# A change to a kernel

A Trainium2 kernel in raw Bass. Each change is traced through the code before it is run; then its result is given, and at the end why.

## The inputs

From the reference program:

~~~python
D_MODEL = 1024
BATCH = 1
SEQ = 512
DEPTH = 2
DEC_BATCH = 8
DEC_SEQ = 8
PAST_LEN = 1024
PAGE_SIZE = 128
LRU_WIDTH = 256
LRU_BLOCKS = 4
LRU_BW = LRU_WIDTH // LRU_BLOCKS
CONV_WIDTH = 4
LRU_C = 8.0
MLA_HEADS = 8
Q_RANK = 256
KV_RANK = 128
QK_NOPE = 64
QK_ROPE = 32
V_HEAD = 64
ROPE_THETA = 10000.0
Q_BLOCK = 128
GLA_HEADS = 4
GLA_DK = 32
GLA_DV = 64
GLA_GATE_RANK = 16
GLA_TAU = 16.0
GLA_CHUNK = 16
MLA_WIDTH = MLA_HEADS * V_HEAD
GLA_WIDTH = GLA_HEADS * GLA_DV
MIX_WIDTH = LRU_WIDTH + MLA_WIDTH + GLA_WIDTH
IN_SIZES = (LRU_WIDTH, LRU_WIDTH, Q_RANK, KV_RANK, QK_ROPE,
            GLA_HEADS * GLA_DK, GLA_HEADS * GLA_DK, GLA_WIDTH, GLA_GATE_RANK, GLA_WIDTH)
IN_COLS = sum(IN_SIZES)
N_GROUPS = 4
EXPERTS_PER_GROUP = 8
N_EXPERTS = N_GROUPS * EXPERTS_PER_GROUP
TOP_K = 2
D_EXPERT = 256
EPS = 1e-6
kernel_name = 'hymba_rglru_mla_gla_hmoe_step'
F32 = jnp.float32
~~~

The reference program's inputs, by name, type and shape:

~~~text
x_prompt: float32 [1, 512, 1024]
x_sample: float32 [8, 8, 1024]
cache_ckv: float32 [2, 80, 128, 128]
cache_kpe: float32 [2, 80, 128, 32]
page_table: int32 [8, 8]
state_conv: float32 [2, 8, 3, 256]
state_lru: float32 [2, 8, 256]
state_gla: float32 [2, 8, 4, 32, 64]
norm1_g: float32 [2, 1024]
w_in: float32 [2, 1024, 1712]
conv_w: float32 [2, 4, 256]
conv_b: float32 [2, 256]
lru_wa: float32 [2, 4, 64, 64]
lru_ba: float32 [2, 256]
lru_wi: float32 [2, 4, 64, 64]
lru_bi: float32 [2, 256]
lru_lambda: float32 [2, 256]
q_norm_g: float32 [2, 256]
w_uq: float32 [2, 256, 768]
kv_norm_g: float32 [2, 128]
w_uk: float32 [2, 128, 8, 64]
w_uv: float32 [2, 128, 8, 64]
gla_wa2: float32 [2, 16, 128]
gla_ba: float32 [2, 128]
gla_norm_g: float32 [2, 64]
out_norm_g: float32 [2, 1024]
w_out: float32 [2, 1024, 1024]
norm2_g: float32 [2, 1024]
router_wg: float32 [2, 1024, 4]
router_bg: float32 [2, 4]
router_we: float32 [2, 1024, 32]
router_be: float32 [2, 32]
w_gate: float32 [2, 32, 1024, 256]
w_up: float32 [2, 32, 1024, 256]
w_down: float32 [2, 32, 256, 1024]
final_norm_g: float32 [1024]
~~~

## The kernel

This version passes the check below. Parts that the changes do not touch are left out, as marked.

~~~python
from contextlib import ExitStack
import numpy as np
import concourse.bass as bass
from concourse import mybir
F32 = mybir.dt.float32
BF16 = mybir.dt.bfloat16
I32 = mybir.dt.int32
U32 = mybir.dt.uint32
ALU = mybir.AluOpType
ACT = mybir.ActivationFunctionType
AX_X = mybir.AxisListType.X
P = 128
DEPTH, D, SEQ, NB, NQ = 2, 1024, 512, 8, 8
NS = NB * NQ
T = SEQ + NS
TT = 5
KT = D // P
HALF = T // 2
PAGE, NPAGE = 128, 8
HEADS, NOPE, ROPE, VH = 8, 64, 32, 64
GH, GDK, GDV, CH = 4, 32, 64, 16
NCH = SEQ // CH
EXPERTS, GROUPS, EPG, DE = 32, 4, 8, 256
EPS = 1e-6
SCALE = float(NOPE + ROPE) ** -0.5
NEG = -1e30
RING = 6
SLOTS = 64
PER = T // SLOTS
EMPTY = 4096
MAXBLK = EXPERTS + (2 * T) // SLOTS
TABLE = MAXBLK + PER + 1
XE = 3 + SEQ
SEXT = NQ + 3
HE = SEQ + NB * (NQ + 1)
_o = np.cumsum([0, 256, 256, 256, 128, 32, 128, 128, 256, 16, 256])
X_LRU, Y_LRU, C_Q, C_KV, K_PE, G_Q, G_K, G_V, G_A, G_O = (int(v) for v in _o[:10])
ZT = 14
Z_X, Z_Y, Z_CQ, Z_CKV, Z_PE, Z_GQ, Z_GK, Z_GV, Z_GO = 0, 2, 4, 6, 7, 8, 9, 10, 12
Z_ORDER = [4, 5, 6, 7, 0, 1, 2, 3, 8, 9, 10, 11, 12, 13]
ATT_STEPS = HEADS * 4 + 4
STATE_STEPS = (0, 1, 2, 4, 6)
INTER_STEP = STATE_STEPS[-1] + 1
DP_STEPS = [INTER_STEP + 1 + d + d // 12 for d in range(CH)]
SAMPLE_AT = (14, 19, 24, 29)
EARLY_STEP = 30
ROWS_ORDER = (4, 0, 1, 2, 3)
MERGE_ORDER = (0, 1, 6, 7, 2, 3, 4, 5)
NORM_GROUPS = {0: (0, 2, 256), 2: (2, 4, 256), 1: (4, 8, 512)}
GN_STEP = DP_STEPS[-1] + 2
def rows_of(t):
    return P if t < TT - 1 else NS
C_ID, C_TRI, C_ONE, C_BLK, C_BM = 0, 128, 256, 384, 512
C_EVEN, C_ODD, C_IOTA, C_CM, C_QM, C_TOK, C_RST = 768, 1344, 1920, 2048, 2064, 2068, 2078
C_HALF = 2078 + T
C_PAIR = C_HALF + 1
C_SEL = C_PAIR + 36
C_END = C_SEL + P
M_CAUSAL, M_SAMPLE, M_ID = 0, 128, 384
M_END = 512
V_CW, V_CB, V_BA, V_BI, V_LAM, V_QN, V_KN, V_GB, V_GN, V_ON, V_SC, V_SL = (
    0, 8, 10, 12, 14, 16, 18, 19, 20, 21, 29, 77)
V_END = 93
def constants():
# ... lines 65 to 74 left out
    pos = np.concatenate([np.arange(SEQ), np.tile(PAGE * NPAGE + np.arange(NQ), NB)]).astype(np.float32)
# ... lines 76 to 102 left out
def attention_order(s):
    ahead, n = 2, HEADS * 4
    if s < n:
        yield ("s", s // 4, s % 4)
    if ahead <= s < n + ahead:
        yield ("pt", (s - ahead) // 4, (s - ahead) % 4)
    if s > ahead and (s - ahead) % 8 == 0:
        yield ("pv", (s - ahead) // 8 - 1)
        yield ("rs", (s - ahead) // 8 - 1)
def z_steps():
    for h in range(2):
        for m in Z_ORDER[:4]:
            yield m, h
    for m in Z_ORDER[4:]:
        for h in range(2):
            yield m, h
# ... lines 119 to 170 left out
def hybrid_step(nc, a, o):
# ... lines 172 to 175 left out
    with ExitStack() as ctx:
        def sb(name, shape, dt=F32):
            return ctx.enter_context(nc.sbuf_tensor(name, shape, dt))
        def sem(name):
            return ctx.enter_context(nc.semaphore(name))
# ... lines 181 to 200 left out
        bank = [ctx.enter_context(nc.psum_tensor(f"bank{b}", [P, 512], F32)) for b in range(8)]
        ident, tri, ones, blk64 = (cst[:, k:k + P] for k in (C_ID, C_TRI, C_ONE, C_BLK))
        turn_by = [cst[:, k:k + T] for k in (C_EVEN, C_ODD)]
        sel = cst[:, C_SEL:C_SEL + P]
        iota = cst[:, C_IOTA:C_IOTA + P]
        idb = mask[:, M_ID:M_ID + P]
        def cut(region, at, *dims):
            n = int(np.prod(dims))
            v = region[:, at:at + n]
            if len(dims) == 1:
                return v
            names = "abcd"[:len(dims)]
            return v.rearrange(f"p ({' '.join(names)}) -> p {' '.join(names)}",
                               **{k: d for k, d in zip(names, dims)})
# ... lines 215 to 221 left out
        wout = [cut(rg, 0, KT, 512), cut(ra, 0, KT, 512)]
        xT = cut(rb, 0, 4, 2, SLOTS)
        act1 = cut(rb, 1024, P)
        act2 = cut(rb, 1280, P)
        actT = cut(rb, 1536, 2, SLOTS)
        warm = cut(rb, 1800, 1)
        cq = cut(re, 0, 2, T)
# ... lines 229 to 270 left out
        kpg = cut(rg, 8192, 2, NPAGE, P)
        CKV, CKVT = slice(0, P), slice(P, 2 * P)
        sprob, sprob_new = cut(rg, 10240, 1024), cut(re, 2944, NS)
        spT, spT_new = cut(rg, 11264, 8, P), cut(re, 3008, P)
        osq = cut(rg, 4096, 8, T)
        ors = cut(re, 8960, 3, T)
        wgu_at = [(rg, 0), (rg, 6144), (re, 0), (re, 6144), (rf, 0), (ra, 512)]
        wdn_at = [(rg, 4096), (rg, 10240), (re, 4096), (re, 10240), (re, 12416), (rb, 2048)]
        wgu = [cut(r, at, KT, 512) for r, at in wgu_at]
        wdn = [cut(r, at, 2, D) for r, at in wdn_at]
        h_rows = nc.dram_tensor("h_rows", (T, D), F32).ap()
        h_halves = h_rows.rearrange("t (h d) -> (t h) d", h=2)
        y_rows = nc.dram_tensor("y_rows", (2 * T, D), F32).ap()
        y_halves = y_rows.rearrange("t (h d) -> (t h) d", h=2)
        full = [sem(f"bank{b}_full") for b in range(8)]
        read = [sem(f"bank{b}_read") for b in range(8)]
        names = """const_in mask_in mask_cast vec_in gain_in wq_in uk_in uv_in wlru_in wa2_in gstate_in router_in
            ctail_out lru_out ckv_out kpe_out gla_out xs_ready ssq_ready q_ready ckv_ready kpe_ready sq_ready
            pads_ready conv_ready lru_steps r_ready a_ready coef_ready la_ready cum_ready kd_ready qbd_ready
            gmsk_ready kt_ready diff_ready exp_ready w_ready gn_ready out_c max_ready rs_ready s_max s_sums
            merged osq_ready ors_ready route_ready sel_ready staged rows_turned xt_ready gu_done silu_done
            act_ready at_done actt_ready down_done y_ready combined ygat_used place_ready
            vector_steps scalar_steps final_ready table_ready slot_copied lru_saved lnexp tailsaved
            gelu gexp oacc_ready oacc_steps gsq out_b sel_exp sel_exp_done home_copied""".split()
        S = {n: sem(n) for n in names}
        win_in = [sem(f"win{k}_in") for k in range(4)]
        page_in = [sem(f"page{k}_in") for k in range(2)]
        kpage_in = [sem(f"kpage{k}_in") for k in range(2)]
        wout_in = [sem(f"wout{k}_in") for k in range(2)]
        gathered = [sem(f"gathered{k}") for k in range(2)]
        y_stored = [sem(f"y_stored{k}") for k in range(2)]
        wgu_in = [sem(f"wgu{k}_in") for k in range(RING)]
        wdn_in = [sem(f"wdn{k}_in") for k in range(RING)]
        block = ctx.enter_context(nc.Block())
        def begin(pe, L, key):
            b, n = place[key]
            if L * uses[b] + n > 0:
                pe.wait_ge(read[b], L * uses[b] + n)
            return bank[b]
        def done(ins, key):
            ins.then_inc(full[place[key][0]], 1)
        def take(eng, L, key):
            b, n = place[key]
            eng.wait_ge(full[b], L * uses[b] + n + 1)
            return bank[b]
        def give(ins, key):
            ins.then_inc(read[place[key][0]], 1)
        def after(eng, L, key):
            b, n = place[key]
            eng.wait_ge(read[b], L * uses[b] + n + 1)
        def steps(eng, name):
            count = [0]
            def link(ins):
                count[0] += 1
                ins.then_inc(S[name], 1)
                eng.wait_ge(S[name], count[0])
            return link
# ... lines 328 to 336 left out
        WUSES = [sum(1 for n in range(ZT) if n % 4 == k) for k in range(4)]
# ... lines 338 to 358 left out
        def xs_free(eng, n, t):
            if n < 2 * DEPTH and n % 2 == 0 and t >= 2:
                take(eng, n // 2, ("hn", t - 2, 1))
            if n % 2 == 1 and n > 1:
                eng.wait_ge(rows_out[t % 2], 16 * (n // 2) * (3 if t % 2 == 0 else 2))
            if n == 2 * DEPTH and t >= 2:
                eng.wait_ge(y_out[t % 2], 16 * (t // 2))
        def tiles(n):
            return ROWS_ORDER if n % 2 == 1 else range(TT)
        def turn(n, t):
            return TT * n + (ROWS_ORDER.index(t) if n % 2 == 1 else t) + 1
        def turned(kind, t, g):
            r = rows_of(t)
            if kind == "hn":
                return hT[:, 4 * g:4 * g + 4, t * P:t * P + r]
            at = t * P if t < 3 else (t - 3) * P
            return hmT[t // 3][:, 4 * g:4 * g + 4, at:at + r]
        def normed(n, t):
            return xs2[t] if n % 2 == 1 else xs[:, t % 2, :]
        def x_done(eng, n, t):
            if n % 2 == 1:
                if t == TT - 1:
                    after(eng, n // 2, ("wos",))
                else:
                    after(eng, n // 2, ("wo", 0, t))
                    after(eng, n // 2, ("wo", 1, t))
            elif n > 0:
                eng.wait_ge(S["combined"], TT * (n // 2 - 1) + t + 1)
        def block_counts(eng):
            even = eng.value_load(blocks[0:1, 66:67], min_val=0, max_val=DEPTH * (MAXBLK + 1))
            pairs = (eng.value_load(blocks[0:1, 65:66], min_val=EXPERTS, max_val=MAXBLK) + 1) >> 1
            return even, pairs
        def key_rows(eng, copy, L, p):
            bk, key = take(eng, L, ("kn", p)), ("kn", p)
            copy(kt[0:NOPE, 2 * p, :], bk[0:NOPE, :])
            give(copy(kt[NOPE:P, 2 * p + 1, :], bk[NOPE:P, :]), key)
        @block.sync
        def _(sp):
# ... lines 397 to 405 left out
            def load_gain(n, row):
                if n > 0:
                    sp.wait_ge(S["xs_ready"], TT * n)
                sp.dma_start(gain, row.to_broadcast([P, D])).then_inc(S["gain_in"], 16)
            for L in range(DEPTH):
                if L > 0:
                    sp.wait_ge(S["combined"], TT * (L - 1) + 1)
                sp.dma_start(vec[:, :], a["vecs"][L]).then_inc(S["vec_in"], 16)
                for n, m in enumerate(Z_ORDER):
# ... lines 415 to 421 left out
                    if n == 3:
                        if L > 0:
                            sp.wait_ge(S["combined"], TT * L)
                        sp.dma_start(cut(re, 1152, 2048), a["wq"][L]).then_inc(S["wq_in"], 16)
                        sp.dma_start(wlru[:, :], a["wlru"][L]).then_inc(S["wlru_in"], 16)
# ... lines 427 to 454 left out
                def expert_weights(e, pieces):
                    w = a["w_moe"][L, e] if isinstance(e, int) else \
                        a["w_moe"][L, bass.ds(e, 1)].rearrange("a c p n -> (a c) p n")
                    return w[pieces].rearrange("c p n -> p c n")
                def load_gate_up(e, s):
                    region, at = wgu_at[s]
                    sp.dma_start(cut(region, at, 4, 1024), expert_weights(e, slice(0, 4))).then_inc(wgu_in[s], 16)
                def load_down(e, s):
                    region, at = wdn_at[s]
                    sp.dma_start(cut(region, at, 2, 1024), expert_weights(e, slice(4, 6))).then_inc(wdn_in[s], 16)
# ... lines 465 to 488 left out
                def reload_slot(g, s):
                    over = sp.value_load(blocks[0:1, bass.ds(g * RING + (33 + s - RING + 1), 1)],
                                         min_val=1, max_val=MAXBLK)
                    sp.wait_ge(S["down_done"], over + done_before + L)
                    load_gate_up(g * RING + s, s)
                    load_down(g * RING + s, s)
# ... lines 495 to 522 left out
        def _(pool):
# ... lines 524 to 526 left out
            for L in range(DEPTH):
                if L > 0:
                    pool.wait_ge(S["combined"], TT * L)
                pool.wait_ge(S["vec_in"], 16 * (L + 1))
                nc.gpsimd.memset(xext[:, :, 0:3], 0.0)
# ... lines 532 to 613 left out
                def pause(cell):
                    nc.gpsimd.tensor_tensor(sm[0:1, cell:cell + 1], cst[0:1, 0:1], cst[0:1, 0:1], ALU.mult)
                def next_slots(k, block):
                    nc.gpsimd.tensor_copy(slot_now[k][:, :], slots[:, block]).then_inc(S["slot_copied"], 1)
                def gather_rows(k):
                    nc.gpsimd.indirect_dma_start(
                        xg[k], None, h_halves, bass.IndirectOffsetOnAxis(ap=slot_now[k][:, 0:1], axis=0),
                        bounds_check=2 * T - 1, oob_is_err=False) \
                        .then_inc(gathered[k], 16)
                def scatter_rows(k):
                    nc.gpsimd.indirect_dma_start(
                        y_halves, bass.IndirectOffsetOnAxis(ap=home_now[k][:, 0:1], axis=0), ysb[k], None,
                        bounds_check=4 * T - 1, oob_is_err=False) \
                        .then_inc(y_stored[k], 16)
# ... lines 628 to 637 left out
                with pool.Fori(0, pairs) as p:
                    for k in range(2):
# ... lines 640 to 645 left out
                        gather_rows(k)
                        pool.wait_ge(S["y_ready"], even + n + L + 2)
                        pause(213)
                        nc.gpsimd.tensor_copy(home_now[k][:, :], homes[:, bass.ds(n, 1)]) \
# ... lines 650 to 660 left out
        def _(act):
            link = steps(act, "scalar_steps")
            copy, fn = nc.scalar.copy, nc.scalar.activation
            def half_out(L, kind, t, g=0):
                bk, r = take(act, L, (kind, t, g)), rows_of(t)
                give(copy(turned(kind, t, g),
                          bk[:, :].rearrange("p (k n) -> p k n", k=4)[:, :, 0:r]), (kind, t, g))
            def norm_sums(n):
                junk = cut(rb, 0, D) if n % 2 == 1 else cut(rg, 0, D)
                for t in tiles(n):
                    r = rows_of(t)
                    if n == 0:
                        act.wait_ge(x_in[t], 16)
                    x_done(act, n, t)
                    link(fn(junk[:r, :], x[:r, t, :], ACT.Square, accum_out=sm[:r, t:t + 1]))
                    fn(sm[:r, 5 + t:6 + t], sm[:r, t:t + 1], ACT.Sqrt, scale=1.0 / D, bias=eps_col[:r]) \
                        .then_inc(S["ssq_ready"], 1)
                    if n % 2 == 0 and n < 2 * DEPTH and t >= 1:
                        half_out(n // 2, "hn", t - 1)
                        half_out(n // 2, "hn", t - 1, 1)
                    if n % 2 == 1 and t < 3:
                        half_out(n // 2, "hm", ROWS_ORDER[t])
                    if n % 2 == 1 and t == 2:
                        half_out(n // 2, "hm", 2)
            def rstds(L, *what):
                for key, dst, n, signal in what:
                    bk = take(act, L, key)
                    give(fn(dst, bk[:, 0:HALF], ACT.Ln, scale=1.0 / n, bias=eps_col), key)
                for key, dst, n, signal in what:
                    after(act, L, key)
                    fn(dst, dst, ACT.Exp, scale=-0.5).then_inc(S[signal], 1)
            xc, R, I, C, H = lru
            def gates(L, t):
                for k, dst in ((0, R), (1, I)):
                    bk = take(act, L, ("gate", t, k))
                    give(fn(dst[:, 0:SEQ], bk[:, :], ACT.Tanh, scale=0.5,
                            bias=sm[:, 22 + 2 * k + t:23 + 2 * k + t]), ("gate", t, k))
                bk = take(act, L, ("gate", t, 2))
                for k, dst in ((0, R), (1, I)):
                    last = fn(dst[:, SEQ:].rearrange("p (b c) -> p b c", c=NQ + 1)[:, :, 1:],
                              bk[:, k * NS:(k + 1) * NS].rearrange("p (b q) -> p b q", q=NQ), ACT.Tanh,
                              scale=0.5, bias=sm[:, 22 + 2 * k + t:23 + 2 * k + t])
                give(last, ("gate", t, 2))
            def decay(L, t):
                act.wait_ge(S["r_ready"], 4 * L + 2 * t + 1)
                link(fn(C, R, ACT.Tanh))
                fn(R, R, ACT.Exp).then_inc(S["a_ready"], 1)
            def input_scale(L, t):
                act.wait_ge(S["r_ready"], 4 * L + 2 * t + 2)
                fn(C, C, ACT.Sqrt).then_inc(S["a_ready"], 1)
            def gelu(L, t):
                act.wait_ge(S["gelu"], 4 * L + 2 * t + 1)
                fn(I[:, 0:T], yl[:, t, :], ACT.Square).then_inc(S["a_ready"], 1)
                act.wait_ge(S["gelu"], 4 * L + 2 * t + 2)
                fn(I[:, 0:T], I[:, 0:T], ACT.Tanh, scale=0.7978845608028654).then_inc(S["a_ready"], 1)
            act.wait_ge(S["final_ready"], 1)
            for L in range(DEPTH):
# ... lines 718 to 781 left out
                def decays(d):
                    act.wait_ge(S["diff_ready"], CH * L + d + 1)
                    n = NCH * (CH - d)
                    last = fn(gdiff[:, d % 2, 0:n], gdiff[:, d % 2, 0:n], ACT.Exp)
                    if d < NQ:
                        n = NB * (NQ - d)
                        last = fn(gdiff[:, d % 2, SEQ:SEQ + n], gdiff[:, d % 2, SEQ:SEQ + n], ACT.Exp)
                    last.then_inc(S["exp_ready"], 1)
                def sample_exp(p):
                    act.wait_ge(S["s_max"], 4 * L + p + 1)
                    for k, dst in enumerate((sprob[:, 0:512], sprob[:, 512:1024], sprob_new)):
                        bk = take(act, L, ("ss", p, k))
                        give(fn(dst, bk[:, 0:512 if k < 2 else NS], ACT.Exp, bias=sm[:, 84:85],
                                accum_out=sm[:, 85 + k:86 + k]), ("ss", p, k))
                def probabilities_out(p):
                    for k in range(3):
                        bk = take(act, L, ("sp", p, k))
                        if k < 2:
                            give(copy(spT[:, 4 * k:4 * k + 4, :], bk[:, :].rearrange("p (j q) -> p j q", j=4)),
                                 ("sp", p, k))
                        else:
                            give(copy(spT_new[:NS, :], bk[:NS, 0:P]), ("sp", p, k))
                def sample_out(p):
                    bk = take(act, L, ("svt", p))
                    give(copy(qas[:, 2 * p:2 * p + 2, :], bk[:, 0:P].rearrange("p (b c) -> p b c", b=2)), ("svt", p))
                def squares(slots):
                    for n in slots:
                        fn(osq[:, n, :], merged[MERGE_ORDER[n]], ACT.Square).then_inc(S["osq_ready"], 1)
                def group_rstds(*groups):
                    rstds(L, *[(("osum", g, h), ors[:, g, cols], NORM_GROUPS[g][2], "ors_ready")
                               for g in groups for h, cols in enumerate(halves)])
                for s in range(ATT_STEPS):
# ... lines 814 to 824 left out
                    if 0 <= w < 4 * HEADS:
                        hd, i = w // 4, w % 4
                        key = ("pt", hd, i)
                        bk = take(act, L, key)
                        give(copy(pT[hd % 3][:, i * (i + 1) // 2:(i + 1) * (i + 2) // 2, :],
                                  bk[:, 0:(i + 1) * P].rearrange("p (k q) -> p k q", q=P)), key)
                    if s < 4 * HEADS:
# ... lines 832 to 836 left out
                    if s < 4:
                        bk = take(act, L, ("v", s))
                        give(copy(vt[:, s, :], bk[:, :]), ("v", s))
                    if s == 1:
                        for e in range(2):
                            bk = take(act, L, ("qa", e))
                            give(copy(qas[:, :, :].rearrange("p b (h e q) -> p e h b q", e=2, q=NQ)[:, e],
                                      bk[:, 0:4 * NS].rearrange("p (h b q) -> p h b q", b=NB, q=NQ)), ("qa", e))
                        bk = take(act, L, ("ctok",))
                        give(copy(ctok[:NS, :], bk[:NS, 0:P]), ("ctok",))
                        for e in range(2):
                            bk = take(act, L, ("qp", e))
                            give(copy(qp[:, :, :].rearrange("p b (h e q) -> p e h b q", e=2, q=NQ)[:, e],
                                      bk[:, 0:4 * NS].rearrange("p (h b q) -> p h b q", b=NB, q=NQ)), ("qp", e))
                    if s >= 10 and (s - 2) % 8 == 0:
                        p = (s - 2) // 8 - 1
                        bk = take(act, L, ("rs", p))
                        if p > 0:
                            after(act, L, ("pv", p - 1))
                        give(copy(spread, bk[:, :]), ("rs", p))
                    for p, at in enumerate(SAMPLE_AT):
                        if s == at + 1:
# ... lines 859 to 875 left out
                squares(range(4, 8))
                group_rstds(1)
                norm_sums(2 * L + 1)
                bk = take(act, L, ("lt", 0))
                give(copy(lgT[:, 0:3 * P], bk[:, 0:3 * P]), ("lt", 0))
                half_out(L, "hm", 3)
                bk = take(act, L, ("lt", 1))
                give(copy(lgT[:, 3 * P:T], bk[:, 0:P + NS]), ("lt", 1))
                act.wait_ge(S["sel_exp"], L + 1)
                fn(r_diff, r_diff, ACT.Exp).then_inc(S["sel_exp_done"], 1)
                act.wait_ge(S["route_ready"], L + 1)
                def rows_transposed(n):
                    act.wait_ge(S["rows_turned"], n)
                    copy(xT, bank[0][:, :].rearrange("p (k h n) -> p k h n", k=4, h=2)).then_inc(S["xt_ready"], 1)
                done_before = act.value_load(blocks[0:1, 99:100], min_val=0, max_val=DEPTH * MAXBLK)
                rows_transposed(done_before + 2 * L + 1)
                fn(warm, eps_col, ACT.Silu)
                even, pairs = block_counts(act)
                with act.Fori(0, pairs * 2) as n:
                    act.wait_ge(S["gu_done"], done_before + n + L + 1)
                    fn(act1, bank[2][:, 0:P], ACT.Silu).then_inc(S["silu_done"], 1)
                    rows_transposed(done_before + n + 2 * L + 2)
            norm_sums(2 * DEPTH)
        @block.vector
        def _(dve):
            V = nc.vector
            link = steps(dve, "vector_steps")
            def norm_rows(n, tiles):
                dve.wait_ge(S["gain_in"], 16 * (n + 1))
                for t in tiles:
                    r = rows_of(t)
                    xs_free(dve, n, t)
                    dve.wait_ge(S["ssq_ready"], turn(n, t))
                    link(V.reciprocal(sm[:r, 5 + t:6 + t], sm[:r, 5 + t:6 + t]))
                    V.scalar_tensor_tensor(normed(n, t)[:r, :], x[:r, t, :], sm[:r, 5 + t:6 + t], gain[:r, :],
                                           ALU.mult, ALU.mult).then_inc(S["xs_ready"], 1)
            link(V.memset(sm[:, :], 0.0))
            V.memset(eps_col, EPS).then_inc(S["final_ready"], 1)
            dve.wait_ge(S["final_ready"], 1)
            dve.wait_ge(S["const_in"], 16)
            for L in range(DEPTH):
                if L == 0:
                    norm_rows(0, range(TT))
# ... lines 919 to 963 left out
                def log_decay(t):
                    dve.wait_ge(S["conv_ready"], 2 * L + t + 1)
                    for k in range(3):
                        after(dve, L, ("gate", t, k))
                    V.tensor_scalar(R, R, 1.0, c1[:, t:t + 1], ALU.add, ALU.mult).then_inc(S["r_ready"], 1)
                    link(V.scalar_tensor_tensor(I, I, 1.0, xc, ALU.add, ALU.mult))
                def one_less(t):
                    dve.wait_ge(S["a_ready"], 8 * L + 4 * t + 1)
                    link(V.tensor_scalar(H, C, -1.0, 1.0, ALU.mult, ALU.add))
                    link(V.reciprocal(H, H))
                    V.scalar_tensor_tensor(C, C, -2.0, H, ALU.mult, ALU.mult).then_inc(S["r_ready"], 1)
                def scan(t):
                    dve.wait_ge(S["a_ready"], 8 * L + 4 * t + 2)
                    link(V.scalar_tensor_tensor(C, C, 0.5, I, ALU.mult, ALU.mult))
                    V.memset(seqs(R)[:, :, 0], 0.0)
                    V.tensor_copy(seqs(C)[:, :, 0], vec[:, V_SL + NB * t:V_SL + NB * (t + 1)]) \
                        .then_inc(S["gelu"], 1)
                    dve.wait_ge(S["gelu"], 4 * L + 2 * t + 1)
                    link(V.tensor_tensor_scan(H, R, C, 0.0, ALU.mult, ALU.add))
                    if L > 0 and t == 0:
                        dve.wait_ge(S["lru_out"], 16 * L)
                    V.tensor_copy(sm[:, 110 + 9 * t:111 + 9 * t], H[:, SEQ - 1:SEQ])
                    V.tensor_copy(sm[:, 111 + 9 * t:119 + 9 * t], seqs(H)[:, :, NQ]).then_inc(S["lru_saved"], 1)
# ... lines 987 to 1101 left out
                def inter_out(g):
                    bk, key = take(dve, L, ("inter", g)), ("inter", g)
                    n, at = (256, 256 * g) if g < 2 else (NS, SEQ)
                    give(V.tensor_copy(oacc[:, :, at:at + n], bk[:, 0:2 * n].rearrange("p (j n) -> p j n", j=2)), key)
                    after(dve, L, key)
                def chunked(v, n, at, k):
                    size, part = (CH, v[:, 0:SEQ]) if k == 0 else (NQ, v[:, SEQ:T])
                    return part.rearrange("p (c n) -> p c n", n=size)[:, :, at:at + n]
                def packed(v, n, k):
                    return (v[:, 0:NCH * n] if k == 0 else v[:, SEQ:SEQ + NB * n]) \
                        .rearrange("p (c n) -> p c n", n=n)
# ... lines 1113 to 1157 left out
                def sample_max(p):
                    for k, n in enumerate((512, 512, NS)):
                        bk = take(dve, L, ("ss", p, k))
                        ins = V.tensor_reduce(sm[:, 80 + k:81 + k], bk[:, 0:n], AX_X, ALU.max)
                    link(ins)
                    V.tensor_reduce(sm[:, 84:85], sm[:, 80:83], AX_X, ALU.max, negate=True).then_inc(S["s_max"], 1)
                def sample_divide(p):
                    for k in range(3):
                        after(dve, L, ("ss", p, k))
                    link(V.tensor_reduce(sm[:, 88:89], sm[:, 85:88], AX_X, ALU.add))
                    V.reciprocal(sm[:, 89:90], sm[:, 88:89]).then_inc(S["s_sums"], 1)
                def sample_rows(p):
                    bk = take(dve, L, ("sv", p))
                    dve.wait_ge(S["s_sums"], 4 * L + p + 1)
                    give(V.tensor_scalar(svs[:, p % 2, :], bk[:, 0:P], sm[:, 89:90], None, ALU.mult), ("sv", p))
                def normed_groups(slots, ready):
                    dve.wait_ge(S["ors_ready"], 6 * L + ready)
                    for n in slots:
                        k, g = MERGE_ORDER[n], (0, 0, 2, 2, 1, 1, 1, 1)[n]
                        V.scalar_tensor_tensor(merged[k], merged[k], vec[:, V_ON + k:V_ON + k + 1], ors[:, g, :],
                                               ALU.mult, ALU.mult).then_inc(S["merged"], 1)
# ... lines 1179 to 1231 left out
                def add_rows(n, t):
                    key = ("wo", n, t)
                    bk, half = take(dve, L, key), x[:, t, 512 * n:512 * n + 512]
                    give(V.tensor_tensor(half, half, bk[:, :], ALU.add), key)
                def half_out(t):
                    bk, r = take(dve, L, ("hm", t, 1)), rows_of(t)
                    give(V.tensor_copy(turned("hm", t, 1), bk[:, :].rearrange("p (k n) -> p k n", k=4)[:, :, 0:r]),
                         ("hm", t, 1))
# ... lines 1240 to 1304 left out
                r_cnt = r_tot[:, TT - 1, :]
                link(V.tensor_scalar(r_nb, r_cnt, float(SLOTS), 1.0, ALU.is_gt, ALU.add))
                for k in range(2, PER):
                    link(V.scalar_tensor_tensor(r_nb, r_cnt, float(k * SLOTS), r_nb, ALU.is_gt, ALU.add))
                link(V.tensor_tensor_scan(r_tab[:, 34:66], ones[:, 0:EXPERTS], r_nb, 0.0, ALU.mult, ALU.add))
                V.tensor_copy(r_tab[:, 0:32], r_nb)
                link(V.tensor_scalar(r_tab[:, 66:99], r_tab[:, 33:66], sm[:, 190:191], None, ALU.add))
                link(V.tensor_copy(r_tab[:, 99:100], sm[:, 191:192]))
                if L > 0:
                    dve.wait_ge(S["combined"], TT * L)
                V.tensor_copy(blocks[0:1, 0:100], r_tab[0:1, 0:100]).then_inc(S["route_ready"], 1)
                link(V.tensor_tensor(sm[:, 191:192], sm[:, 191:192], r_tab[:, 65:66], ALU.add))
                link(V.tensor_scalar(r_pairs, iota[:, 0:32], 2.0, r_tab[:, 65:66], ALU.mult, ALU.is_lt))
                link(V.tensor_reduce(sm[:, 192:193], r_pairs, AX_X, ALU.add))
                link(V.scalar_tensor_tensor(sm[:, 190:191], sm[:, 192:193], 2.0, sm[:, 190:191], ALU.mult, ALU.add))
                link(V.tensor_scalar(r_hi, r_rank, float(SLOTS), None, ALU.is_ge))
                for k in range(2, PER):
                    link(V.scalar_tensor_tensor(r_hi, r_rank, float(k * SLOTS), r_hi, ALU.is_ge, ALU.add))
                link(V.scalar_tensor_tensor(r_rank, r_hi, -float(SLOTS), r_rank, ALU.mult, ALU.add))
                link(V.tensor_tensor(r_hi, r_hi, r_tab[:, 33:65].unsqueeze(1).to_broadcast([P, TT, EXPERTS]), ALU.add))
                for src, dst in ((r_hi, r_h2), (r_rank, r_l2)):
# ... lines 1326 to 1329 left out
                for n in range(2 * TT):
                    V.tensor_scalar(r_lo1[:, n, :].rearrange("p (h s) -> p h s", h=2),
                                    iota[:, 0:SLOTS].unsqueeze(1).to_broadcast([P, 2, SLOTS]),
                                    r_l2[:, n:n + 1], None, ALU.is_equal)
                    V.tensor_scalar(r_hi1[:, n, :], iota[:, 0:TABLE], r_h2[:, n:n + 1],
                                    cst[:, C_TOK + n:C_TOK + n + 1], ALU.is_equal, ALU.mult) \
                        .then_inc(S["place_ready"], 1)
                dve.wait_ge(S["sel_exp_done"], L + 1)
                link(V.tensor_reduce(r_sum, r_diff[:, :, 0:GROUPS], AX_X, ALU.add))
# ... lines 1339 to 1342 left out
                bk = take(dve, L, ("table",))
                give(V.tensor_scalar(r_home, bk[:, 0:TABLE], 2.0, cst[:, C_HALF:C_HALF + 1], ALU.mult, ALU.add),
                     ("table",))
                after(dve, L, ("table",))
                link(V.tensor_scalar(r_second, r_home, 2.0 * T, -2.0 * T, ALU.is_ge, ALU.mult))
                V.tensor_tensor(slots[:, :], r_home, r_second, ALU.add).then_inc(S["table_ready"], 1)
                link(V.tensor_copy(homes[:, :], r_home))
                V.memset(sm[:, 204:205], 0.0).then_inc(S["y_ready"], 1)
                dve.wait_ge(S["route_ready"], L + 1)
                done_before = dve.value_load(blocks[0:1, 99:100], min_val=0, max_val=DEPTH * MAXBLK)
                even, pairs = block_counts(dve)
                def stage(k, landed, n):
                    dve.wait_ge(gathered[k], ((even >> 1) + landed + 2 * L) * 16)
                    dve.wait_ge(S["rows_turned"], done_before + n + 2 * L)
                    V.tensor_copy(rows_now, xg[k]).then_inc(S["staged"], 1)
                def block_pair(p):
                    for k in range(2):
                        n = p * 2 + k
                        dve.wait_ge(S["silu_done"], even + n + 1)
                        V.tensor_tensor(act2, act1, bank[2][:, P:2 * P], ALU.mult).then_inc(S["act_ready"], 1)
                        dve.wait_ge(S["at_done"], done_before + n + L + 1)
                        V.tensor_copy(actT, bank[4][:, 0:P].rearrange("p (h n) -> p h n", h=2)) \
                            .then_inc(S["actt_ready"], 1)
                        stage(k, p + 2, n + 2)
                        dve.wait_ge(S["down_done"], done_before + n + L + 1)
                        if not isinstance(p, int):
                            dve.wait_ge(y_stored[k], ((even >> 1) + p) * 16)
                        V.tensor_copy(ysb[k], bank[5][:, :]).then_inc(S["y_ready"], 1)
                if L > 0:
                    dve.wait_ge(S["rows_turned"], done_before + 2 * L)
                dve.wait_ge(gathered[0], ((even >> 1) + 2 * L + 1) * 16)
                V.tensor_copy(rows_now, xg[0]).then_inc(S["staged"], 1)
                stage(1, 1, 1)
                block_pair(0)
                with dve.Fori(1, pairs) as p:
                    block_pair(p)
                for n in range(2 * TT):
                    t, k = n // 2, n % 2
                    r = rows_of(t)
                    dve.wait_ge(ygat_in[n], 16 * (L + 1))
                    if k == 1:
                        dve.wait_ge(S["ygat_used"], 2 * TT * L + n)
                    ins = V.scalar_tensor_tensor(x[:r, t, :], ygat[:r, n, :], sm[:r, 100 + 5 * k + t:101 + 5 * k + t],
                                                 x[:r, t, :], ALU.mult, ALU.add)
                    ins.then_inc(S["ygat_used"], 1)
                    if k == 1:
                        dve.wait_ge(S["ygat_used"], 2 * TT * L + n + 1)
                        V.memset(sm[:, 205:206], 0.0).then_inc(S["combined"], 1)
                        if t > 0:
                            norm_rows(2 * L + 2, (t - 1,))
                norm_rows(2 * L + 2, (TT - 1,))
        @block.tensor
        def _(pe):
            mm, tr = nc.tensor.matmul, nc.tensor.transpose
            pe.wait_ge(S["const_in"], 16)
            pe.wait_ge(S["mask_cast"], 1)
            def transpose_rows(L, kind, n, tiles):
                for t in tiles:
                    r = rows_of(t)
                    pe.wait_ge(S["xs_ready"], turn(n, t))
                    for g in range(2):
                        bk = begin(pe, L, (kind, t, g))
                        for k in range(4):
                            ins = tr(bk[:, k * P:k * P + r], normed(n, t)[:r, (4 * g + k) * P:(4 * g + k + 1) * P],
                                     ident[:r, :r])
                        done(ins, (kind, t, g))
            for L in range(DEPTH):
# ... lines 1410 to 1413 left out
                def gate_products(t):
# ... lines 1415 to 1417 left out
                    for k in range(2):
                        bk = begin(pe, L, ("gate", t, k))
                        done(mm(bk[:, :], wlru[:, (2 * k + t) * P:(2 * k + t + 1) * P], lru[0][:, 0:SEQ],
                                start=True, stop=True), ("gate", t, k))
                    bk = begin(pe, L, ("gate", t, 2))
                    for k in range(2):
                        ins = mm(bk[:, k * NS:(k + 1) * NS], wlru[:, (2 * k + t) * P:(2 * k + t + 1) * P], xcs,
                                 start=True, stop=True)
                    done(ins, ("gate", t, 2))
                for m, h in z_steps():
# ... lines 1428 to 1443 left out
                    if m == Z_X + 1:
                        pe.wait_ge(S["sq_ready"], 6 * (L + 1))
                        for h, cols in enumerate(halves):
                            bk = begin(pe, L, ("qsum", h))
                            mm(bk[:, 0:HALF], ones, sq[:, 0, cols], start=True, stop=False)
                            done(mm(bk[:, 0:HALF], ones, sq[:, 1, cols], start=False, stop=True), ("qsum", h))
                        for h, cols in enumerate(halves):
                            bk = begin(pe, L, ("kvsum", h))
                            done(mm(bk[:, 0:HALF], ones, sq[:, 2, cols], start=True, stop=True), ("kvsum", h))
                        for h, cols in enumerate(halves):
                            after(pe, L, ("z", Z_PE, h))
                            bk = begin(pe, L, ("kr", h))
                            done(mm(bk[:, 0:HALF], sel[0:2 * ROPE, :], kpeT[0:2 * ROPE, cols], start=True, stop=True),
                                 ("kr", h))
                        gate_products(0)
                    if m == Z_Y + 1:
# ... lines 1460 to 1471 left out
                        for h, cols in enumerate(halves):
                            bk = begin(pe, L, ("alpha", h))
                            done(mm(bk[:, 0:HALF], wa2[64:80, :], gaT[64:80, cols], start=True, stop=True), ("alpha", h))
                        pe.wait_ge(S["uk_in"], 32 * (L + 1))
                        for p in range(4):
                            bk = begin(pe, L, ("kn", p))
                            done(mm(bk[:, :], uk[:, p * P:(p + 1) * P], ckvT[:, 0:SEQ], start=True, stop=True), ("kn", p))
                    if m == Z_GV + 1:
                        for n in range(3):
# ... lines 1481 to 1498 left out
                def state_products(t):
                    r = rows_of(t)
                    bk = begin(pe, L, ("delta", t))
                    pe.wait_ge(S["gmsk_ready"], 4 * TT * L + 4 * t + 4)
                    for h in range(GH):
                        ins = mm(bk[32 * h:32 * h + 32, :], ktok[:r, t, 32 * h:32 * h + 32],
                                 gmsk[(4 * t + h) % 8][:r, :], start=True, stop=True)
                    done(ins, ("delta", t))
# ... lines 1507 to 1534 left out
                def gla_norm_sums():
                    pe.wait_ge(S["gsq"], L + 1)
                    for j in range(2):
                        for h, cols in enumerate(halves):
                            bk = begin(pe, L, ("gnorm", j, h))
                            done(mm(bk[:, 0:HALF], blk64, gtmp[:, j, cols], start=True, stop=True), ("gnorm", j, h))
# ... lines 1541 to 1583 left out
                def sample_turn(p):
                    after(pe, L, ("sv", p))
                    bk = begin(pe, L, ("svt", p))
                    done(tr(bk[:, 0:P], svs[:, p % 2, :], ident), ("svt", p))
                def value_rows(t):
                    bk = begin(pe, L, ("v", t))
                    done(mm(bk[:, :], ckvT[:, t * P:(t + 1) * P], uv, start=True, stop=True), ("v", t))
# ... lines 1591 to 1607 left out
                def group_sums(g):
                    n0, n1, _ = NORM_GROUPS[g]
                    pe.wait_ge(S["osq_ready"], 8 * L + n1)
                    for h, cols in enumerate(halves):
                        bk = begin(pe, L, ("osum", g, h))
                        for n in range(n0, n1):
                            ins = mm(bk[:, 0:HALF], ones, osq[:, n, cols], start=n == n0, stop=n == n1 - 1)
                        done(ins, ("osum", g, h))
# ... lines 1616 to 1686 left out
                for hd in range(HEADS):
                    ins = mm(bk[64 * (hd % 2):64 * (hd % 2) + 64, NS * (hd // 2):NS * (hd // 2 + 1)],
                             uv[:, hd * VH:(hd + 1) * VH], qas[:, :, NQ * hd:NQ * (hd + 1)], start=True, stop=True)
                done(ins, ("uvs",))
                def out_products(bk, n, t, slots):
                    r = rows_of(t)
                    for i in slots:
                        k = MERGE_ORDER[i]
                        if n == 0 and t == 0:
                            pe.wait_ge(S["merged"], 8 * L + i + 1)
                        ins = mm(bk[:r, :], merged[k][:, t * P:t * P + r], wout[n][:, k, :],
                                 start=i == 0, stop=i == 7)
                    return ins
                def router_products(part):
                    n = 3 * P if part == 0 else P + NS
                    bk = begin(pe, L, ("lt", part))
                    for k in range(KT):
                        at = 64 * (k % 2)
                        ins = mm(bk[at:at + 64, 0:n], wrt[:, 64 * k:64 * k + 64], hmT[part][:, k, :],
                                 start=k < 2, stop=k >= KT - 2)
                    done(ins, ("lt", part))
# ... lines 1708 to 1743 left out
                for part in range(2):
                    after(pe, L, ("lt", part))
                    for t in range(3 * part, min(3 * part + 3, TT)):
                        r = rows_of(t)
                        ins = mm(logits[:r, 36 * t:36 * t + 36], lgT[:, t * P:t * P + r],
                                 cst[:, C_PAIR:C_PAIR + 36], start=True, stop=True)
                done(ins, ("logits",))
                pe.wait_ge(S["sel_ready"], L + 1)
                bk = begin(pe, L, ("rank",))
                for at, weights in ((0, tri), (TT * EXPERTS, ones)):
                    mm(bk[:, at:at + 128], weights, r_any[:, 0:4, :], start=True, stop=True)
                    ins = mm(bk[:, at + 128:at + 160], weights[:NS, :], r_any[:NS, 4, :], start=True, stop=True)
                done(ins, ("rank",))
                bk = begin(pe, L, ("table",))
                for n in range(2 * TT):
                    r = rows_of(n // 2)
                    pe.wait_ge(S["place_ready"], 2 * TT * L + n + 1)
                    ins = mm(bk[:, 0:TABLE], r_lo1[:r, n, :], r_hi1[:r, n, :], start=n == 0, stop=n == 2 * TT - 1)
                done(ins, ("table",))
                after(pe, L, ("table",))
                pe.wait_ge(S["route_ready"], L + 1)
                def rows_transpose(n):
                    pe.wait_ge(S["staged"], n)
                    for k in range(4):
                        ins = tr(bank[0][:, k * P:(k + 1) * P], rows_now[:, k * P:(k + 1) * P], ident)
                    ins.then_inc(S["rows_turned"], 1)
                even = pe.value_load(blocks[0:1, 66:67], min_val=0, max_val=DEPTH * (MAXBLK + 1))
                rows_transpose(even + 2 * L + 1)
                def expert(g, s):
                    loads = L * (EXPERTS // RING + (s < EXPERTS % RING)) + 1
                    count = pe.value_load(blocks[0:1, bass.ds(g * RING + s, 1)], min_val=1, max_val=PER)
                    ever = pe.value_load(blocks[0:1, bass.ds(g * RING + (66 + s), 1)], min_val=0,
                                         max_val=DEPTH * (MAXBLK + 1))
                    with pe.Fori(0, count) as c:
                        pe.wait_ge(wgu_in[s], (g + loads) * 16)
                        pe.wait_ge(S["xt_ready"], ever + c + L + 1)
                        for k in range(KT):
                            for h in range(2):
                                ins = mm(bank[2][SLOTS * h:SLOTS * (h + 1), 0:DE], xT[:, k % 4, k // 4, :],
                                         wgu[s][:, k, h * DE:(h + 1) * DE], start=k == 0, stop=k == KT - 1)
                        ins.then_inc(S["gu_done"], 1)
                        rows_transpose(ever + c + 2 * L + 2)
                        pe.wait_ge(S["act_ready"], ever + c + 1)
                        tr(bank[4][:, 0:P], act2, ident).then_inc(S["at_done"], 1)
                        pe.wait_ge(S["actt_ready"], ever + c + 1)
                        pe.wait_ge(S["y_ready"], ever + c + L + 1)
                        pe.wait_ge(wdn_in[s], (g + loads) * 16)
                        for k in range(2):
                            for n in range(2):
                                ins = mm(bank[5][SLOTS * n:SLOTS * (n + 1), :], actT[:, k, :],
                                         wdn[s][:, k, 512 * n:512 * n + 512], start=k == 0, stop=k == 1)
                        ins.then_inc(S["down_done"], 1)
                with pe.Fori(0, EXPERTS // RING) as g:
                    for s in range(RING):
                        expert(g, s)
                for s in range(EXPERTS % RING):
                    expert(EXPERTS // RING, s)
                here = pe.value_load(blocks[0:1, 65:66], min_val=EXPERTS, max_val=MAXBLK)
                pe.wait_ge(S["xt_ready"], even + here + L + 1)
                pe.wait_ge(S["y_ready"], even + here + L + 1)
                for name in ("gu_done", "rows_turned", "at_done", "down_done"):
                    mm(bank[7][0:1, 0:1], ident[:, 0:1], ident[:, 0:1], start=True, stop=True).then_inc(S[name], 1)
_INS = ["x_prompt", "x_sample", "cst", "msk", "vecs", "norm1_g", "norm2_g", "final_norm_g", "win", "wq", "uk", "ukT", "w_uv",
        "wlru", "gla_wa2", "wrt", "rbias", "w_out", "w_moe",
        "cache", "cache_kpe", "page_table", "state_gla"]
_OUTS = {
    "y_prompt": (SEQ, D), "y_sample": (NS, D), "ckv": (DEPTH, P, T), "kpe": (DEPTH, ROPE, T),
    "conv": (DEPTH, P, 2, 27), "lru": (DEPTH, P, 2, 9), "gla_p": (DEPTH, P, GDV), "gla_s": (DEPTH, P, NB, GDV),
}
def lay_out(i):
    f = {k: np.asarray(v) for k, v in i.items()}
    cst, msk = constants()
    d = {k: f[k] for k in ("norm1_g", "norm2_g", "final_norm_g", "w_uv", "gla_wa2", "w_out")}
    gate, up = (f[k].reshape(DEPTH, EXPERTS, KT, P, 2, P).transpose(0, 1, 3, 2, 4, 5) for k in ("w_gate", "w_up"))
    gate_up = np.stack([gate, up], axis=5).reshape(DEPTH, EXPERTS, P, KT * 2 * DE)
    down = f["w_down"].reshape(DEPTH, EXPERTS, 2, P, D).transpose(0, 1, 3, 2, 4).reshape(DEPTH, EXPERTS, P, 2 * D)
    d["w_moe"] = np.concatenate([gate_up, down], axis=3).reshape(DEPTH, EXPERTS, P, 6, D).transpose(0, 1, 3, 2, 4)
    d["w_uv"] = d["w_uv"].reshape(DEPTH, P, HEADS * VH)
    d["x_prompt"] = f["x_prompt"].reshape(SEQ, D)
    d["x_sample"] = f["x_sample"].reshape(NS, D)
    d["cst"], d["msk"] = cst, msk
    def cols(v):
        return np.moveaxis(v.reshape(DEPTH, -1, P), 1, 2)
    d["vecs"] = np.concatenate([
        cols(f["conv_w"]), cols(f["conv_b"]), cols(f["lru_ba"]), cols(f["lru_bi"]), cols(f["lru_lambda"]),
        cols(f["q_norm_g"]), cols(f["kv_norm_g"]), cols(f["gla_ba"]),
        cols(np.tile(f["gla_norm_g"], (1, 2))), cols(f["out_norm_g"]),
# ... lines 1831 to 1877 left out
def kernel(**inputs):
    import concourse.bacc as bacc
    from concourse.bass_utils import run_bass_kernel_spmd
    nc = bacc.Bacc("TRN2", target_bir_lowering=False, num_devices=1)
    arrays = lay_out(inputs)
    a = {n: nc.dram_tensor(f"in_{n}", v.shape, mybir.dt.from_np(v.dtype), kind="ExternalInput").ap()
         for n, v in arrays.items()}
    o = {n: nc.dram_tensor(f"out_{n}", s, F32, kind="ExternalOutput").ap() for n, s in _OUTS.items()}
    hybrid_step(nc, a, o)
    r = run_bass_kernel_spmd(nc, [{f"in_{n}": v for n, v in arrays.items()}], core_ids=[0])
    return hand_back({n: r.results[0][f"out_{n}"] for n in _OUTS})
~~~

## The check

Each version is built for the chip and then run in the instruction-level simulator with its race detector on. The run must end, and the outputs must be finite and agree with the reference within bounds. A version can fail by a data race, a semaphore race, a deadlock, NaN or inf, wrong values, a read of memory that it has not written, or a refusal by the build. The simulator fills memory that was never written with NaN and refuses most reads of bytes that still belong to an earlier tile.

## Change 1, to the kernel above

~~~diff
--- before.py
+++ after.py
@@ -289,7 +289,7 @@
             pads_ready conv_ready lru_steps r_ready a_ready coef_ready la_ready cum_ready kd_ready qbd_ready
             gmsk_ready kt_ready diff_ready exp_ready w_ready gn_ready out_c max_ready rs_ready s_max s_sums
             merged osq_ready ors_ready route_ready sel_ready staged rows_turned xt_ready gu_done silu_done
-            act_ready at_done actt_ready down_done y_ready combined ygat_used place_ready
+            act_ready at_done actt_ready actt_second down_done y_ready combined ygat_used place_ready
             vector_steps scalar_steps final_ready table_ready slot_copied lru_saved lnexp tailsaved
             gelu gexp oacc_ready oacc_steps gsq out_b sel_exp sel_exp_done home_copied""".split()
         S = {n: sem(n) for n in names}
@@ -894,6 +894,8 @@
                 with act.Fori(0, pairs * 2) as n:
                     act.wait_ge(S["gu_done"], done_before + n + L + 1)
                     fn(act1, bank[2][:, 0:P], ACT.Silu).then_inc(S["silu_done"], 1)
+                    act.wait_ge(S["at_done"], done_before + n + L + 1)
+                    copy(actT[:, 1, :], bank[4][:, SLOTS:P]).then_inc(S["actt_second"], 1)
                     rows_transposed(done_before + n + 2 * L + 2)
             norm_sums(2 * DEPTH)
         @block.vector
@@ -1361,8 +1363,7 @@
                         dve.wait_ge(S["silu_done"], even + n + 1)
                         V.tensor_tensor(act2, act1, bank[2][:, P:2 * P], ALU.mult).then_inc(S["act_ready"], 1)
                         dve.wait_ge(S["at_done"], done_before + n + L + 1)
-                        V.tensor_copy(actT, bank[4][:, 0:P].rearrange("p (h n) -> p h n", h=2)) \
-                            .then_inc(S["actt_ready"], 1)
+                        V.tensor_copy(actT[:, 0, :], bank[4][:, 0:SLOTS]).then_inc(S["actt_ready"], 1)
                         stage(k, p + 2, n + 2)
                         dve.wait_ge(S["down_done"], done_before + n + L + 1)
                         if not isinstance(p, int):
@@ -1789,6 +1790,8 @@
                         pe.wait_ge(S["y_ready"], ever + c + L + 1)
                         pe.wait_ge(wdn_in[s], (g + loads) * 16)
                         for k in range(2):
+                            if k == 1:
+                                pe.wait_ge(S["actt_second"], ever + c + 1)
                             for n in range(2):
                                 ins = mm(bank[5][SLOTS * n:SLOTS * (n + 1), :], actT[:, k, :],
                                          wdn[s][:, k, 512 * n:512 * n + 512], start=k == 0, stop=k == 1)
~~~

### Trace

1. The diff, hunk by hunk.
   - Names list: adds semaphore `actt_second`.
   - Scalar loop: after the Silu, waits `at_done` and copies `bank[4][:, SLOTS:P]` to `actT[:, 1, :]`, raising `actt_second`.
   - Vector `block_pair`: the copy shrinks to `bank[4][:, 0:SLOTS]` into `actT[:, 0, :]`, still raising `actt_ready`.
   - Tensor `expert`: before the k=1 matmuls, waits `actt_second >= ever + c + 1`.

2. Shapes and legality. `SLOTS` is 64 and `P` is 128. The old copy viewed columns 0..127 as h=2 by n=64, so h=0 is columns 0..63 and h=1 is 64..127. The new halves match exactly. ScalarE and VectorE may both read PSUM and write SBUF. The destinations are disjoint 64-element runs of `actT = cut(rb, 1536, 2, SLOTS)`. Values are unchanged, and both halves have a writer.

3. Do the counts of `actt_second` agree? The scalar loop runs `pairs * 2` times, one increment each. The vector loop runs the same number of blocks. With 33 blocks in layer 0, pairs is 17, so both semaphores end at 34. `even` accumulates 2 × pairs through `sm[:, 190:191]`, so layer 1 begins with `ever = 34` for its first block, and PE waits for 35, the first increment of that layer. At c=0 of layer 0 the wait is 1; at block 16 it is 17; at block 32 it is 33. The counts hold.

4. Does the new wait on `at_done` ever stall for good? For block n it needs `done_before + n + L + 1`. Layer 0, n=0: value 1, raised by `tr(bank[4][:, 0:P], act2, ident)`. That transpose needs `act_ready`, which needs `silu_done`, raised before the new wait. PE's `rows_transpose` ahead of it needs `staged`, which the vector queue issued in the preceding stage. For the padding block n=33 of a 33-block layer, the tail matmul into `bank[7]` raises `at_done` to 34. PE reaches that tail with `xt_ready >= 34`: the initial one plus one from each of blocks 0..32. This closes without a cycle.

5. Can ACT overwrite `actT[:, 1, :]` while the previous down products read it? Its wait is on block n's transpose, which follows block n-1's down products in PE order. The Trainium skill's TensorE page states that matmuls start and complete in program order, so the increment follows those reads. This closes. PE reads the new half only after `pe.wait_ge(S["actt_second"], ever + c + 1)`, so that read-after-write closes too.

6. Can PE overwrite `bank[4]` for block n+1 under ACT's read? PE has already waited for block n's `actt_second` before its k=1 products, ahead of the next transpose. This closes. On the padding block PE does not take that wait, but the following layer's normalized rows depend on `ssq_ready` from `norm_sums`, issued after this loop on the FIFO ACT queue; with the wait on `xs_ready`, the printed row path gives an order there.

7. What orders the two reads of bank 4 against each other? The vector side is `dve.wait_ge(S["at_done"], done_before + n + L + 1)` followed by its copy. The scalar side is `act.wait_ge(S["at_done"], done_before + n + L + 1)` followed by its copy. At layer 0, n=0 both are released by the same increment to 1. ACT has finished its Silu, since `act2` depended on it, and DVE has finished `act2`, since the transpose depended on that. Neither waits for `actt_ready` or `actt_second` of the other before reading.

8. Do the disjoint columns help? The rows are all 128 partitions, so all four quadrants are shared, and columns 0..63 and 64..127 lie in one 2 KiB bank. The Trainium skill's PSUM page says ScalarE and VectorE reads of one bank and quadrant at once raise `PSUM_COLLISION`, disjoint columns included, and return mostly wrong data. The neighbouring bank 2 accesses are different: `dve.wait_ge(S["silu_done"], even + n + 1)` orders the Silu read before the vector multiply. Nothing similar exists for bank 4, so this suspicion stands from the first block.

9. Ranking. Semaphore values, deadlock, coverage of `actT` and PE's waits close. The unordered ScalarE and VectorE reads of bank 4 come first, with both engines released together on every block. The forecast is a PSUM bank conflict; the remaining doubt is whether the detector treats two reads as a conflict, as the hardware does.

Verdict before the run: it fails with a data race (chance of passing: 17 in 100).

### Result

The version failed with a data race.

~~~text
PsumBankConflict: PSUM bank conflict (core 0): Activation READ(bank4) and the earlier DVE READ(bank4) both use PSUM bank 4, partitions 0-31, and nothing orders them: the earlier instruction is DVE instruction #545 and engine Activation is only synchronized with DVE instructions through #544.
Prior Instruction I-6491 : DVE TensorCopy wait:S[at_done]>=R[DVE_tmp_6482] out=[dt.float32@rb_set+1536:[[4096, 128], [1, 64]]] in=[dt.float32@bank4_set:[[512, 128], [1, 64]]]  update:S[actt_ready]++1
Current Instruction I-4685 : ACT TensorCopy wait:S[at_done]>=R[Activation_tmp_4680] out=[dt.float32@rb_set+1600:[[4096, 128], [1, 64]]] in=[dt.float32@bank4_set+64:[[512, 128], [1, 64]]]  update:S[actt_second]++1
~~~

## Why change 1 failed

Another version passed the same check. Against the failing version (the hunks that bear on the fault; 2 others are left out):

~~~diff
--- before.py
+++ after.py
@@ -894,8 +894,6 @@
                 with act.Fori(0, pairs * 2) as n:
                     act.wait_ge(S["gu_done"], done_before + n + L + 1)
                     fn(act1, bank[2][:, 0:P], ACT.Silu).then_inc(S["silu_done"], 1)
-                    act.wait_ge(S["at_done"], done_before + n + L + 1)
-                    copy(actT[:, 1, :], bank[4][:, SLOTS:P]).then_inc(S["actt_second"], 1)
                     rows_transposed(done_before + n + 2 * L + 2)
             norm_sums(2 * DEPTH)
         @block.vector
@@ -1364,6 +1362,8 @@
                         V.tensor_tensor(act2, act1, bank[2][:, P:2 * P], ALU.mult).then_inc(S["act_ready"], 1)
                         dve.wait_ge(S["at_done"], done_before + n + L + 1)
                         V.tensor_copy(actT[:, 0, :], bank[4][:, 0:SLOTS]).then_inc(S["actt_ready"], 1)
+                        dve.wait_ge(S["at_second"], done_before + n + L + 1)
+                        V.tensor_copy(actT[:, 1, :], bank[6][:, 0:SLOTS]).then_inc(S["actt_second"], 1)
                         stage(k, p + 2, n + 2)
                         dve.wait_ge(S["down_done"], done_before + n + L + 1)
                         if not isinstance(p, int):
@@ -1785,7 +1785,8 @@
                         ins.then_inc(S["gu_done"], 1)
                         rows_transpose(ever + c + 2 * L + 2)
                         pe.wait_ge(S["act_ready"], ever + c + 1)
-                        tr(bank[4][:, 0:P], act2, ident).then_inc(S["at_done"], 1)
+                        mm(bank[4][:, 0:SLOTS], act2, ident[:, 0:SLOTS], start=True, stop=True).then_inc(S["at_done"], 1)
+                        mm(bank[6][:, 0:SLOTS], act2, ident[:, SLOTS:P], start=True, stop=True).then_inc(S["at_second"], 1)
                         pe.wait_ge(S["actt_ready"], ever + c + 1)
                         pe.wait_ge(S["y_ready"], ever + c + L + 1)
                         pe.wait_ge(wdn_in[s], (g + loads) * 16)
~~~

The message reports the two reads of bank 4 that change 1 splits across engines. VectorE runs `V.tensor_copy(actT[:, 0, :], bank[4][:, 0:SLOTS])` and ScalarE runs `copy(actT[:, 1, :], bank[4][:, SLOTS:P])`. Both wait on `at_done` for `done_before + n + L + 1`, raised by one transpose, and neither waits for the other. ScalarE's knowledge of VectorE comes through that transpose, which waited on `act_ready`. It therefore reaches only the multiply that made `act2`, likely DVE #544; the copy is #545 (I-6491), against I-4685. Disjoint columns do not help: 64 + 64 fp32 columns lie in one 2 KiB bank, on the same partitions.

The deciding rule is the Trainium skill's PSUM page: two engines on one bank and quadrant at once collide, reads against reads included. The message enforces it. Before the change, one VectorE copy read both halves.

The repair cures it. It removes the ScalarE copy and lets VectorE read both halves. The second half goes to `bank[6]`, so the second matmul does not write the bank that VectorE reads once `at_done` is raised. The product with `ident[:, SLOTS:P]` gives the same half.

A chip would be harmed whenever the reads overlap: that page measured `PSUM_COLLISION` and mostly wrong data for colliding reads. This kernel's own overlap on a chip is not run.

The trace in hindsight. Steps 7 and 8 decided it: step 7 found that both copies are released by one `at_done` increment with no wait between them, and step 8 applied the bank and quadrant rule despite disjoint columns. The counts recompute: 33 blocks give 17 pairs and 34 trips, layer 1 starts by waiting for 35, and the padding block's `at_done` of 34 comes from the tail matmul. Step 9's open doubt, whether the detector counts two reads as a conflict, is settled by the message. Step 6's order across layers rested partly on left-out lines at the start of the tensor loop; this result does not test it.

To carry over. When a copy out of one PSUM bank is split between VectorE and ScalarE, check for a wait that orders the two reads; a shared producer semaphore and disjoint columns do not separate them within one bank and quadrant.
